# A change to a kernel

A Trainium2 kernel in Tile for eight cores. Each change is traced through the code before it is run; then its result is given, and at the end why.

## The inputs

From the reference program:

~~~python
D_MODEL = 1024
BATCH = 1
SEQ = 512
DEPTH = 2
N_MIXERS = 2
N_A_LAYERS = (DEPTH + N_MIXERS - 1) // N_MIXERS
N_B_LAYERS = DEPTH // N_MIXERS
A_HEADS = D_MODEL // 128
A_DHEAD = D_MODEL // (2 * A_HEADS)
A_VDIM = 2 * A_DHEAD
Q_BLOCK = 128
R_HEADS = max(4, D_MODEL // 256)
R_DK = D_MODEL // R_HEADS
R_DV = 2 * R_DK
CHUNK = 128
D_FF = 4 * D_MODEL
PLE_DIM = 256
EPS = 1e-6
kernel_name = "hybrid_diffattn_retnet_sqrelu_ple"
_drawn_inputs = setup_float32
def setup_float32(seed: int = 0) -> dict:
    key = jax.random.key(0)
    ks = jax.random.split(key, 24)
    f32 = jnp.float32
    def nrm(k, shape, scale):
        return jax.random.normal(k, shape, f32) * scale
    def gain(k, shape):
        return 1.0 + 0.02 * jax.random.normal(k, shape, f32)
    return {
        "x": nrm(ks[0], (BATCH, SEQ, D_MODEL), 1.0),
        "p": nrm(ks[1], (DEPTH, BATCH, SEQ, PLE_DIM), 1.0),
        "norm_mix": gain(ks[2], (DEPTH, D_MODEL)),
        "norm_mlp": gain(ks[3], (DEPTH, D_MODEL)),
        "norm_pe": gain(ks[4], (DEPTH, D_MODEL)),
        "a_w_qkv": nrm(ks[5], (N_A_LAYERS, D_MODEL, 3 * D_MODEL), D_MODEL ** -0.5),
        "a_w_o": nrm(ks[6], (N_A_LAYERS, A_HEADS * A_VDIM, D_MODEL), (A_HEADS * A_VDIM) ** -0.5),
        "a_g_q": gain(ks[7], (N_A_LAYERS, A_DHEAD)),
        "a_g_k": gain(ks[8], (N_A_LAYERS, A_DHEAD)),
        "a_lam_q1": nrm(ks[9], (N_A_LAYERS, A_DHEAD), 0.1),
        "a_lam_k1": nrm(ks[10], (N_A_LAYERS, A_DHEAD), 0.1),
        "a_lam_q2": nrm(ks[11], (N_A_LAYERS, A_DHEAD), 0.1),
        "a_lam_k2": nrm(ks[12], (N_A_LAYERS, A_DHEAD), 0.1),
        "a_g_sub": gain(ks[13], (N_A_LAYERS, A_VDIM)),
        "r_w_in": nrm(ks[14], (N_B_LAYERS, D_MODEL, 2 * R_HEADS * R_DK + 2 * R_HEADS * R_DV), D_MODEL ** -0.5),
        "r_w_out": nrm(ks[15], (N_B_LAYERS, R_HEADS * R_DV, D_MODEL), (R_HEADS * R_DV) ** -0.5),
        "r_g_gn": gain(ks[16], (N_B_LAYERS, R_DV)),
        "mlp_w1": nrm(ks[17], (DEPTH, D_MODEL, D_FF), D_MODEL ** -0.5),
        "mlp_w2": nrm(ks[18], (DEPTH, D_FF, D_MODEL), 0.5 * D_FF ** -0.5),
        "pe_w_up": nrm(ks[19], (DEPTH, PLE_DIM, D_MODEL), PLE_DIM ** -0.5),
        "pe_w_gate": nrm(ks[20], (DEPTH, D_MODEL, D_MODEL), D_MODEL ** -0.5),
    }
def setup_float32(seed=0):
    import zlib
    import numpy as np
    out = dict(_drawn_inputs(seed))
    spreads = {}
    factors = {'norm_mlp': 4.381,
     'norm_pe': 64.0,
     'a_g_q': 3.969,
     'a_g_k': 4.388,
     'a_lam_q1': 4.81,
     'a_lam_k1': 8.0,
     'a_g_sub': 3.858,
     'r_g_gn': 58.29,
     'a_lam_q2': 8.0,
     'a_lam_k2': 8.0}
    for name, (base, spread) in spreads.items():
        noise = np.random.default_rng([zlib.crc32(name.encode()), seed]).standard_normal(out[name].shape)
        drawn = base * np.exp(spread * noise) if base else spread * noise
        out[name] = __import__('jax').numpy.asarray(drawn.astype(out[name].dtype))
    for name, factor in factors.items():
        out[name] = (out[name] * factor).astype(out[name].dtype)
    return out
def setup_inputs():
    return {k: jnp.asarray(v).astype(jnp.bfloat16) for k, v in setup_float32(0).items()}
~~~

## The kernel

This version passes the check below. Parts that the changes do not touch are left out, as marked.

~~~python
import math
from contextlib import ExitStack
import concourse.bass as bass
from concourse import mybir
from concourse.kernels.custom_comms.operand import DstId, remote_transfer
from concourse.kernels.custom_comms.subchip_allgather import plan
from concourse.libnrt import TRN2_NUM_CORES_PER_NODE, PhysicalAddress
from concourse.masks import make_identity
AF = mybir.ActivationFunctionType
OP = mybir.AluOpType
BF = mybir.dt.bfloat16
F32 = mybir.dt.float32
F32R = mybir.dt.float32r
ALL = [list(range(8))]
EPS = 1e-6
SHARD = ("core_a", "core_b", "hbm")
def input_shard_spec():
    return {
        "mlp_w1": (None, None, SHARD),
        "mlp_w2": (None, SHARD, None),
    }
def kernel(tc, ins, outs):
    nc = tc.nc
    out = outs[0]
    x, p_in = ins["x"], ins["p"]
    with (
        tc.sbuf_pool(name="const", bufs=1) as cp,
        tc.sbuf_pool(name="weights", bufs=1) as wp,
        tc.sbuf_pool(name="comm", bufs=1) as mp,
        tc.sbuf_pool(name="work", bufs=1) as kp,
        tc.sbuf_pool(name="small", bufs=2) as sp,
        tc.psum_pool(name="ps", bufs=1) as pp,
    ):
        def bank(dtype=F32, shape=(128, 512)):
            return pp.tile(list(shape), dtype, name="bk", tag="bk", bufs=7)
        def stat_bank():
            return pp.tile([128, 64], F32, name="stb", tag="stb", bufs=1)
        ph = ExitStack()
        hp_ = ph.enter_context(tc.sbuf_pool(name="ph1", bufs=1))
        sp_pid = nc.sync.partition_id()
        act_pid = nc.scalar.partition_id()
        dve_pid = nc.vector.partition_id()
        SYNC = mybir.DependencyInfo(mybir.DependencyClass.Sync, mybir.DependencyReason.DATA)
        def wload(dst, src, after=None):
            d = nc.sync.dma_start(out=dst, in_=src)
            if after is not None:
                tc.add_manual_dep(d.ins, after.ins.name, SYNC, reason="weights load window")
# ... lines 48 to 51 left out
        scr = wp.tile([128, 8, 1024], BF, name="scr", tag="big", bufs=4)
# ... lines 53 to 56 left out
        xo = hp_.tile([64, 1024], BF, name="xo")
        wsrc = ins["a_w_qkv"][0].rearrange("(k p) c -> p k c", p=128)
        for j in (1, 0, 2):
            nc.sync.dma_start(out=wqkv[j], in_=wsrc[:, :, bass.ds(sp_pid * 128 + j * 1024, 128)])
        ident = cp.tile([128, 128], BF, name="ident")
        make_identity(nc, ident[:])
        slopes = cp.tile([128, 8], F32, name="slopes")
        lgs = cp.tile([128, 8], F32, name="lgs")
        for h in range(8):
            nc.gpsimd.memset(slopes[:, h:h + 1], 2.0 ** (-(h + 1)))
            nc.gpsimd.memset(lgs[:, h:h + 1], math.log(1.0 - 2.0 ** (-5 - h // 2)))
        io = hp_.tile([128, 512], F32, name="io")
        nc.gpsimd.iota(io[:], pattern=[[1, 512]], base=-511, channel_multiplier=0,
                       allow_small_or_imprecise_dtypes=True)
        cmask = cp.tile([128, 128], BF, name="cmask")
        nc.gpsimd.memset(cmask[:], 0.0)
        nc.gpsimd.affine_select(out=cmask[:], in_=cmask[:], pattern=[[-1, 128]], compare_op=OP.is_ge,
                                fill=-1.0e30, base=0, channel_multiplier=1)
        io2 = hp_.tile([128, 544], F32, name="io2")
        nc.gpsimd.iota(io2[:], pattern=[[1, 544]], base=-32, channel_multiplier=-1,
                       allow_small_or_imprecise_dtypes=True)
        koff = cp.tile([128, 1], F32, name="koff")
        for g in range(4):
            nc.gpsimd.memset(koff[32 * g:32 * g + 32, :], -32.0 * g)
        vrow0 = cp.tile([16, 128], BF, name="vrow0")
        nc.scalar.dma_start(out=vrow0[:], in_=ins["norm_mix"][:, :].rearrange("l (k p) -> (l k) p", p=128))
        vrow = cp.tile([64, 128], BF, name="vrow")
        nc.vector.memset(vrow[:], 0.0)
        lam4 = cp.tile([128, 4, 64], BF, name="lam4")
        for c in range(2):
            nc.gpsimd.dma_start(out=vrow[49:50, c * 64:(c + 1) * 64], in_=ins["a_g_q"][:, :])
            nc.gpsimd.dma_start(out=vrow[50:51, c * 64:(c + 1) * 64], in_=ins["a_g_k"][:, :])
        nc.gpsimd.dma_start(out=vrow[48:49, :], in_=ins["a_g_sub"][:, :])
        for j, nm in enumerate(("norm_mlp", "norm_pe")):
            nc.sync.dma_start(out=vrow[(j + 1) * 16:(j + 2) * 16, :],
                              in_=ins[nm][:, :].rearrange("l (k p) -> (l k) p", p=128))
        for e in range(2):
            nc.sync.dma_start(out=vrow[51 + e:52 + e, :],
                              in_=ins["r_g_gn"][0:1, bass.ds((sp_pid % 2) * 256 + e * 128, 128)])
        hT = wp.tile([128, 8, 512], F32R, name="hT", tag="big", bufs=4)
        def rows(ap):
            return ap.rearrange("(k p) c -> p k c", p=128)
        def load_big(dst, src, nk, after=None):
            for k in range(0, nk, 2):
                wload(dst[:, k:k + 2, :], src[:, k:k + 2, :], after)
        def new_big(name):
            return wp.tile([128, 8, 1024], BF, name=name, tag="big", bufs=4)
        w1, w2, wg, wu = [None] * 2, [None] * 2, [None] * 2, [None] * 2
        def load_w1(i, after=None):
            w1[i] = wp.tile([128, 8, 512], BF, name=f"w1_{i}", tag="w1")
            load_big(w1[i], rows(ins["mlp_w1"][i]), 8, after)
        def load_w2(i, after=None):
            w2[i] = wp.tile([128, 4, 1024], BF, name=f"w2_{i}", tag="w2")
            load_big(w2[i], rows(ins["mlp_w2"][i]), 4, after)
        def load_wu(i, after=None):
            wu[i] = wp.tile([128, 2, 1024], BF, name=f"wu_{i}", tag="wu")
            load_big(wu[i], rows(ins["pe_w_up"][i]), 2, after)
        isrc = rows(ins["r_w_in"][0])
        osrc = rows(ins["r_w_out"][0])
        wo = new_big("wo")
        for j, nm in enumerate(("a_lam_q1", "a_lam_k1", "a_lam_q2", "a_lam_k2")):
            nc.sync.dma_start(out=lam4[:, j, :], in_=ins[nm][0].partition_broadcast(128))
        load_big(wo, rows(ins["a_w_o"][0]), 8)
        nc.sync.dma_start(out=xo[:], in_=x[0, bass.ds(sp_pid * 64, 64), :])
        po = [hp_.tile([64, 256], BF, name=f"po{i}") for i in range(2)]
        for i in range(2):
            nc.sync.dma_start(out=po[i][:], in_=p_in[i, 0, bass.ds(sp_pid * 64, 64), :])
        load_w1(0)
        load_wu(0)
        load_w2(0)
        wg[0] = new_big("wg_0")
        gsrc = rows(ins["pe_w_gate"][0])
        load_big(wg[0][:, 0:2, :], gsrc[:, 0:2, :], 2)
        nc.scalar.preload_act_table_set("natural_log_exp_and_others")
        ones = cp.tile([128, 128], BF, name="ones")
        nc.vector.memset(ones[:], 1.0)
        ones2 = cp.tile([128, 128], BF, name="ones2")
        nc.vector.memset(ones2[:], 0.0)
        nc.vector.memset(ones2[0:64, 0:64], 1.0)
        nc.vector.memset(ones2[64:128, 64:128], 1.0)
        zeros = cp.tile([128, 128], BF, name="zeros")
        nc.vector.memset(zeros[:], 0.0)
        onesr = cp.tile([1, 128], F32R, name="onesr")
        nc.vector.tensor_copy(onesr[:], ones[0:1, :])
        one11 = cp.tile([1, 1], F32, name="one11")
        nc.vector.memset(one11[:], 1.0)
        eps_t = cp.tile([128, 1], F32, name="eps_t")
        nc.vector.memset(eps_t[:], EPS)
        one_t = cp.tile([128, 1], F32, name="one_t")
        nc.vector.memset(one_t[:], 1.0)
        leps = cp.tile([1, 1], F32, name="leps")
        nc.vector.memset(leps[:], math.log(256 * EPS))
        dtab = cp.tile([128, 544], F32, name="dtab")
        xb = [mp.tile([128, 8, 64], BF, name=f"xb{i}") for i in range(2)]
        xall = mp.tile([128, 4, 8, 2, 64], BF, name="xall")
        xh = [mp.tile([128, 8, 32], BF, name=f"xh{h}") for h in range(2)]
        xr = [mp.tile([128, 8, 8, 32], BF, name=f"xr{h}") for h in range(2)]
        oT = mp.tile([128, 512], BF, name="oT")
        oall = mp.tile([128, 8, 64], BF, name="oall")
        PIECES = [[(0, 4), (4, 4)], [(0, 4), (4, 2), (6, 2)]]
        part = [[mp.tile([128, 8, n * 32], BF, name=f"part{h}{q}") for q, (_, n) in enumerate(PIECES[h])]
                for h in range(2)]
        rsb = [[mp.tile([128, 8, n * 32], BF, name=f"rsb{h}{q}") for q, (_, n) in enumerate(PIECES[h])]
               for h in range(2)]
        qk_all = [mp.tile([128, 2, 2, 256], BF, name=f"qk_all{h}") for h in range(2)]
        rs_own = [mp.tile([128, 32], F32, name=f"rs_own{h}") for h in range(2)]
        rs_all = [mp.tile([128, 8, 32], F32, name=f"rs_all{h}") for h in range(2)]
        ssT = mp.tile([128, 512], BF, name="ssT")
        ssall = mp.tile([128, 8, 64], BF, name="ssall")
        zT = [mp.tile([128, 512], BF, name=f"zT{e}") for e in range(2)]
        zall = [mp.tile([128, 8, 64], BF, name=f"zall{e}") for e in range(2)]
# ... lines 168 to 170 left out
        with tc.collective(replica_groups=ALL, shared_outs=shared, sems=nsem) as cc:
            free = list(cc.sems)
            def gather(dst, src, pat):
                s = free.pop()
                inc = cc.remote_dma_broadcast_einops(dst, src, remote_sem=s, repeat=pat)
                cc.wait_inc(s, inc, acquire=[dst])
            def pair_gather(dst, src):
                s = free.pop()
                for arm in tc.SwitchCoreId([mybir.EngineType.Pool], n=TRN2_NUM_CORES_PER_NODE):
                    me = plan(2, 0)[arm.pa.phys]
                    sends = []
                    for w in me.writes:
                        pa = PhysicalAddress.from_phys(w.dst)
                        sends.append(remote_transfer(dst_ids=[DstId(rid=pa.rid, pnc=pa.pnc)], dma_engine_mask=w.engines,
                                                     remote_sem=s.sem, src=src, dst=dst[:, me.rank]))
                    cc.remote_dma_fused(sends)
                cc.wait_inc(s, 16, acquire=[dst])
            def scatter(dst, src, pat):
                s = free.pop()
                inc = cc.remote_dma_broadcast_einops(dst, src, remote_sem=s, rearrange=pat)
                cc.wait_inc(s, inc, acquire=[dst])
            def warm_pe(n):
                b = bank(F32, (128, 4, 128))
                for w in range(n):
                    mm_ = nc.tensor.matmul(b[:], zeros[:], zeros[:].unsqueeze(1).to_broadcast([128, 4, 128]),
                                           start=w == 0, stop=w == n - 1)
                return mm_
            warm_pe(4)
            xss = kp.tile([128, 4], F32, name="xss")
            def square_x(t, eng):
                if eng is nc.vector:
                    nc.vector.scalar_tensor_tensor(out=part[0][0][:].rearrange("p a b -> p (a b)"), in0=xt[t], scalar=1.0,
                                                   in1=xt[t], op0=OP.mult, op1=OP.mult, accum_out=xss[:, t:t + 1])
                else:
                    nc.scalar.activation(out=scr[:, 7, :], in_=xt[t], func=AF.Square, accum_out=xss[:, t:t + 1])
            slope = cp.tile([128, 1], F32, name="slope")
            nc.vector.tensor_copy(slope[:], slopes[:, bass.ds(dve_pid, 1)])
            lg = cp.tile([128, 1], F32, name="lg")
# ... lines 209 to 212 left out
            gps = bank(BF, (128, 16))
            nc.tensor.transpose(gps[:], vrow0[:], ident[0:16, 0:16])
            gv0 = cp.tile([128, 16], F32, name="gv0")
            nc.vector.tensor_copy(gv0[:], gps[:])
            square_x(0, nc.scalar)
            for t in range(4):
                ts = slice(t * 128, (t + 1) * 128)
                for ks, copy in ((range(0, 4), nc.vector.tensor_copy), (range(4, 8), nc.scalar.copy)):
                    tp = bank(BF, (128, 4, 128))
                    for k in ks:
                        nc.tensor.transpose(tp[:, k % 4, :], xt[t][:, k * 128:(k + 1) * 128], ident[:])
                    copy(hT[:, ks.start:ks.stop, ts], tp[:])
            square_x(1, nc.scalar)
# ... lines 226 to 228 left out
            gv = cp.tile([128, 64], F32, name="gv")
# ... lines 230 to 232 left out
            def fold_qkv(j):
                for eng, a, b in ((nc.vector, 0, 2), (nc.gpsimd, 5, 6), (nc.vector, 2, 5), (nc.gpsimd, 6, 8)):
                    w = hp_.tile([128, b - a, 128], F32R, name=f"wf{j}{a}", tag=f"wf{j > 0}{a}")
                    eng.tensor_tensor(out=w[:], in0=wqkv[j][:, a:b, :],
                                      in1=gmix(0)[:, a:b].unsqueeze(2).to_broadcast([128, b - a, 128]), op=OP.mult)
                    for k in range(a, b):
                        wf[j, k] = w[:, k - a, :]
            KS = (0, 1, 5, 2, 3, 4, 6, 7)
            def qkv_mm(ps, j, ks):
                for k in ks:
                    nc.tensor.matmul(ps[:], wf[j, k], hT[:, k, :], start=k == KS[0], stop=k == KS[-1])
            lprod = cp.tile([128, 2, 64], F32, name="lprod")
            lam4v = lam4[:].rearrange("p (a b) d -> p a b d", b=2)
            lsum = cp.tile([128, 2], F32, name="lsum")
            lexp = cp.tile([128, 2], F32, name="lexp")
            nlam = cp.tile([128, 1], F32, name="nlam")
            xln = kp.tile([128, 4], F32, name="xln")
            xrs = kp.tile([128, 4], F32, name="xrs")
            xms = kp.tile([128, 4], F32, name="xms")
            dms = hp_.tile([128, 4, 128], BF, name="dms")
# ... lines 253 to 259 left out
            def load_win(j, k, after=None):
                c0 = ((sp_pid >> 1) * 256 + (sp_pid % 2) * 1024, sp_pid * 256 + 4096, sp_pid * 256 + 2048)[j]
                o = (0, 512, 256)[j]
                wload(win[:, k:k + 4, o:o + 256], isrc[:, k:k + 4, bass.ds(c0, 256)], after)
            win_chunks = [(j, k) for j in range(3) for k in (0, 4)]
            for t in range(4):
                nc.vector.tensor_scalar(out=dms[:, t, :], in0=ident[:], scalar1=xms[:, t:t + 1], scalar2=64 * EPS,
                                        op0=OP.mult, op1=OP.mult)
            fold_qkv(2)
            gsub = cp.tile([128, 1], F32, name="gsub")
            gq = cp.tile([128, 1], F32, name="gq")
            gk = gv[:, 50:51]
            def load_pT():
                pts = []
                for i in range(2):
                    pps = bank(BF, (128, 2, 64))
                    for k in range(2):
                        nc.tensor.transpose(pps[:, k, :], po[i][:, k * 128:(k + 1) * 128], ident[0:64, 0:64])
                    t = kp.tile([128, 2, 64], BF, name=f"pT{i}")
                    nc.vector.tensor_copy(t[:], pps[:])
                    pts.append(t)
                return pts
            def times_gain(res, g, name, sl=slice(0, 8)):
                t = kp.tile([128, 8, 64], F32, name=name, tag="xg", bufs=2)
                n = sl.stop - sl.start
                nc.gpsimd.tensor_tensor(out=t[:, sl, :], in0=res[:, sl, :],
                                        in1=g[:, sl].unsqueeze(2).to_broadcast([128, n, 64]), op=OP.mult)
                return t
            qps, sqs, ssp, qkl, qk = ({} for _ in range(5))
            def qk_proj(j, ks):
                if j not in qps:
                    qps[j] = bank()
                qkv_mm(qps[j], j, ks)
            def qk_square(j):
                sqs[j] = sp.tile([128, 512], BF, name="sq")
                nc.scalar.activation(out=sqs[j][:], in_=qps[j][:], func=AF.Square)
            def qk_stat(j, parts=(0, 1)):
                if j not in ssp:
                    ssp[j] = bank()
                if 0 in parts:
                    nc.tensor.matmul(ssp[j][:], ones[:], dms[:].rearrange("p a b -> p (a b)"), start=True, stop=False)
                if 1 in parts:
                    nc.tensor.matmul(ssp[j][:], ones2[:], sqs[j][:], start=False, stop=True)
            def qk_rsqrt(j, sl):
                if j not in qkl:
                    qkl[j] = hp_.tile([128, 512], F32, name=f"qkl{j}")
                nc.scalar.activation(out=qkl[j][:, sl], in_=ssp[j][:, sl], func=AF.Ln, scale=1.0 / 64)
                nc.scalar.activation(out=qkl[j][:, sl], in_=qkl[j][:, sl], func=AF.Exp, scale=-0.5)
            def qk_scale(j, sl):
                if j not in qk:
                    qk[j] = hp_.tile([128, 512], F32R, name=f"qk{j}")
                nc.vector.scalar_tensor_tensor(out=qk[j][:, sl], in0=qps[j][:, sl], scalar=gq[:, 0:1] if j == 0 else gk,
                                               in1=qkl[j][:, sl], op0=OP.mult, op1=OP.mult)
            v = hp_.tile([128, 4, 128], BF, name="v")
            B3, B210 = slice(384, 512), slice(0, 384)
            qk_proj(1, KS)
            qk_square(1)
            nc.gpsimd.tensor_tensor(out=lprod[:], in0=lam4v[:, :, 0, :], in1=lam4v[:, :, 1, :], op=OP.mult)
            nc.gpsimd.tensor_scalar(out=io2[:], in0=io2[:], scalar1=koff[:, 0:1], scalar2=None, op0=OP.add)
            qk_proj(0, KS[:4])
            qk_stat(1)
            qk_proj(0, KS[4:])
            qk_rsqrt(1, slice(0, 512))
            qk_square(0)
            qk_stat(0, (0,))
            vtp = bank()
            qkv_mm(vtp, 2, KS[0:2])
            qk_stat(0, (1,))
            vps = stat_bank()
            nc.tensor.matmul(vps[:], vrow[:], ident[0:64, 0:64], start=True, stop=True)
            nc.vector.tensor_copy(gv[:], vps[:])
            nc.vector.tensor_scalar(out=gq[:], in0=gv[:, 49:50], scalar1=0.125, scalar2=None, op0=OP.mult)
            nc.vector.tensor_scalar(out=gsub[:], in0=gv[:, 48:49], scalar1=0.8, scalar2=None, op0=OP.mult)
            qk_rsqrt(0, B3)
            qk_rsqrt(0, B210)
            nc.vector.reduce_sum(lsum[:], lprod[:], axis=mybir.AxisListType.X)
            nc.scalar.activation(out=lexp[:], in_=lsum[:], func=AF.Exp)
            qkv_mm(vtp, 2, KS[2:])
            vt = hp_.tile([128, 512], BF, name="vt")
            nc.scalar.copy(vt[:], vtp[:])
            aT = hp_.tile([128, 4, 512], BF, name="aT")
            xres = kp.tile([128, 8, 64], F32, name="xres0", tag="xres", bufs=2)
            nms = hp_.tile([128, 8], F32, name="nms")
            sums = hp_.tile([128, 8], F32, name="sums")
            rc = hp_.tile([128, 8], F32, name="rc")
            es, dg = {}, {}
            def score_mm(qb):
                n = (qb + 1) * 128
                pss = [bank() for _ in range(2)]
                for c in range(2):
                    nc.tensor.matmul(pss[c][:, 0:n], qk[0][c * 64:c * 64 + 64, qb * 128:(qb + 1) * 128],
                                     qk[1][c * 64:c * 64 + 64, 0:n], start=True, stop=True)
                return pss
            def softmax(qb, pss):
                n = (qb + 1) * 128
                for c in range(2):
                    i = qb * 2 + c
                    s_ = hp_.tile([128, n], F32, name=f"s{i}", tag="sneg", bufs=3)
                    nc.vector.tensor_tensor_reduce(out=s_[:], in0=pss[c][:, 0:n], in1=sbias[:, 512 - n:512], scale=-1.0,
                                                   scalar=3.0e38, op0=OP.add, op1=OP.min, accum_out=nms[:, i:i + 1])
                    e = hp_.tile([128, n], BF, name=f"e{i}")
                    nc.scalar.activation(out=e[:], in_=s_[:], func=AF.Exp, scale=-1.0, bias=nms[:, i:i + 1],
                                         accum_out=sums[:, i:i + 1])
                    es[i] = e
            def diag_scales(qb, n):
                i = qb * 2
                nc.vector.reciprocal(out=rc[:, i:i + n], in_=sums[:, i:i + n])
                nc.vector.tensor_scalar(out=rc[:, i + 1:i + n:2], in0=rc[:, i + 1:i + n:2], scalar1=nlam[:, 0:1],
                                        scalar2=None, op0=OP.mult)
            def diags(qb, n):
                i = qb * 2
                for c in (2, 3, 0, 1)[-n:]:
                    d = hp_.tile([128, 128], BF, name=f"dg{i + c}", tag="dg", bufs=8)
                    nc.vector.tensor_scalar(out=d[:], in0=ident[:], scalar1=rc[:, i + c:i + c + 1], scalar2=None,
                                            op0=OP.mult)
                    dg[i + c] = d
            def combine(qb):
                tp = bank(F32, (128, 4, 128))
                for kb in range(qb + 1):
                    for c in range(2):
                        nc.tensor.matmul(tp[:, kb, :], es[qb * 2 + c][:, kb * 128:(kb + 1) * 128], dg[qb * 2 + c][:],
                                         start=c == 0, stop=c == 1)
                cp_ = nc.scalar.copy if qb >= 1 else nc.vector.tensor_copy
                cp_(aT[:, 0:qb + 1, qb * 128:(qb + 1) * 128], tp[:, 0:qb + 1, :])
            def weighted(qb, po_):
                for kb in range(qb + 1):
                    nc.tensor.matmul(po_[:, (qb % 2) * 128:(qb % 2) * 128 + 128], v[:, kb, :],
                                     aT[:, kb, qb * 128:(qb + 1) * 128], start=kb == 0, stop=kb == qb)
            qk_scale(1, slice(0, 512))
            qk_scale(0, B3)
            qk_scale(0, slice(256, 384))
            p3 = score_mm(3)
            softmax(3, p3)
            p2 = score_mm(2)
            vp = bank(BF, (128, 4, 128))
            for t in range(4):
                nc.tensor.transpose(vp[:, t, :], vt[:, t * 128:(t + 1) * 128], ident[:])
            qk_scale(0, slice(0, 256))
            softmax(2, p2)
            nc.vector.scalar_tensor_tensor(out=nlam[:], in0=lexp[:, 1:2], scalar=-0.2, in1=lexp[:, 0:1],
                                           op0=OP.add, op1=OP.subtract)
            diag_scales(3, 2)
            diags(3, 2)
            p1 = score_mm(1)
            p0 = score_mm(0)
            softmax(1, p1)
            softmax(0, p0)
            warm_pe(8)
            diag_scales(2, 2)
            diags(2, 2)
            nc.vector.tensor_tensor(out=v[:], in0=vp[:], in1=xrs[:].unsqueeze(2).to_broadcast([128, 4, 128]),
                                    op=OP.mult)
            diag_scales(1, 2)
            diags(1, 2)
            diag_scales(0, 2)
            diags(0, 2)
            for qb in (3, 2, 1, 0):
                combine(qb)
            poh = [bank(F32, (128, 256)) for _ in range(2)]
            for h in (1, 0):
                weighted(2 * h + 1, poh[h])
                weighted(2 * h, poh[h])
            osq, oss, ol, orr = {}, {}, {}, {}
            xops = bank(BF, (128, 8, 64))
            for k in range(8):
                nc.tensor.transpose(xops[:, k, :], xo[:, k * 128:(k + 1) * 128], ident[0:64, 0:64])
            for h in (1, 0):
                osq[h] = hp_.tile([128, 256], BF, name=f"osq{h}")
                nc.scalar.activation(out=osq[h][:], in_=poh[h][:], func=AF.Square)
                oss[h] = bank(F32, (128, 256))
                nc.tensor.matmul(oss[h][:], ones[:], osq[h][:], start=True, stop=True)
            mm_ = warm_pe(6)
            for h in (1, 0):
                ol[h] = hp_.tile([128, 256], F32, name=f"ol{h}")
                nc.scalar.activation(out=ol[h][:], in_=oss[h][:], func=AF.Ln, scale=1.0 / 128, bias=eps_t[:, 0:1])
            for h in (1, 0):
                orr[h] = hp_.tile([128, 256], F32, name=f"orr{h}")
                nc.scalar.activation(out=orr[h][:], in_=ol[h][:], func=AF.Exp, scale=-0.5)
                nc.vector.scalar_tensor_tensor(out=oT[:, h * 256:(h + 1) * 256], in0=poh[h][:], scalar=gsub[:, 0:1],
                                               in1=orr[h][:], op0=OP.mult, op1=OP.mult)
            nc.vector.tensor_copy(xres[:], xops[:])
            xg = times_gain(xres, gmlp(0), "xg0")
            scatter(oall[:], oT[:], "R p (S t) -> S p R t")
            load_big(wg[0][:, 2:4, :], gsrc[:, 2:4, :], 2, mm_)
            pT = load_pT()
            nc.scalar.activation(out=dtab[:], in_=io2[:], func=AF.Exp, scale=lg[:, 0:1])
            nc.gpsimd.tensor_scalar(out=io2[:], in0=io2[:], scalar1=0.0, scalar2=None, op0=OP.is_ge)
            nc.gpsimd.tensor_tensor(out=dtab[:], in0=dtab[:], in1=io2[:], op=OP.mult)
            warm_pe(1)
            HALF = [slice(0, 32), slice(32, 64)]
            def project_out(nk, lhs, rhs, xres, xg, g, xb_t, name, pre=None, loads=None):
                banks = [bank(F32, (128, 2, 64)) for _ in range(4)]
                if pre is not None:
                    for q in range(4):
                        nc.tensor.matmul(banks[q][:].rearrange("p a b -> p (a b)"), zeros[:], ident[:],
                                         start=True, stop=False, skip_group_check=True)
                        for mm in range(2):
                            for k in pre:
                                mm_ = nc.tensor.matmul(banks[q][:, mm, :], lhs(k, q * 2 + mm), rhs(k),
                                                       start=False, stop=False, skip_group_check=True)
                                if loads is not None:
                                    loads(mm_)
                nr = kp.tile([128, 8, 64], F32, name=name, tag="xres", bufs=2)
                ks = [k for k in range(nk) if pre is None or k not in pre]
# ... lines 464 to 479 left out
            def own_logs(st, n, name):
                l = kp.tile([128, n], F32, name=name, tag=f"ownl{n}", bufs=2)
                nc.scalar.activation(out=l[:], in_=st, func=AF.Ln, scale=1.0 / 1024, bias=eps_t[:, 0:1])
                return l
            def stat_mm(st, sq, ks):
                for k in ks:
                    nc.tensor.matmul(st, ones[:], sq[:, k, :], start=k == 0, stop=k == 7)
            def bc(ap, n, w=32):
                return ap.unsqueeze(1).to_broadcast([128, n, w])
            def gbc(g, n, w=32):
                return g.unsqueeze(2).to_broadcast([128, n, w])
            def up_proj(i, g):
# ... lines 492 to 496 left out
                t = kp.tile([128, 8, 64], F32, name=f"up{i}", tag="up", bufs=2)
# ... lines 498 to 500 left out
                tg = kp.tile([128, 8, 64], F32, name=f"upg{i}", tag="up", bufs=2)
                nc.gpsimd.tensor_tensor(out=tg[:], in0=t[:], in1=gbc(g, 8, 64), op=OP.mult)
                return t, tg
            def mlp_ple(i, xres, gnext, send, hook, warm, xnext, tail):
# ... lines 505 to 507 left out
                sq = sp.tile([128, 8, 64], BF, name="sqo")
                nc.scalar.activation(out=sq[:], in_=xres[:], func=AF.Square)
                def xk(k, h):
                    return xall[:, k // 2, :, k % 2, HALF[h]]
                hh = [[], []]
                def relu2(h, m, ps):
                    split = h == 0 and m == 3
                    rl = hp_.tile([128, 256], F32 if split else BF, name="rlf" if split else "rl", bufs=1 if split else 2)
                    nc.scalar.activation(out=rl[:], in_=ps[:], func=AF.Relu)
                    t = hp_.tile([128, 256], BF, name=f"h{h}{m}")
                    if split:
                        nc.scalar.activation(out=t[:], in_=rl[:], func=AF.Square)
                    else:
                        nc.vector.scalar_tensor_tensor(out=t[:], in0=ps[:], scalar=0.0, in1=rl[:], op0=OP.max,
                                                       op1=OP.mult)
                    hh[h].append(t)
                hp = [bank(F32, (128, 256)) for _ in range(4)]
                for q in range(4):
                    for m in range(4):
                        for k in (2 * q, 2 * q + 1):
                            mm_ = nc.tensor.matmul(hp[m][:], w1[i][:, k, m * 128:(m + 1) * 128], xk(k, 0),
                                                   start=k == 0, stop=k == 7)
                    hook(("a", q), mm_)
                for m in range(4):
                    relu2(0, m, hp[m])
                st = stat_bank()
                stat_mm(st[:], sq, range(8))
                def ffn_in(m):
                    ps = bank(F32, (128, 256))
                    for k in range(8):
                        mm_ = nc.tensor.matmul(ps[:], w1[i][:, k, m * 128:(m + 1) * 128], xk(k, 1),
                                               start=k == 0, stop=k == 7)
                    relu2(1, m, ps)
                    hook(("b", m), mm_)
                ffn_in(0)
                l = own_logs(st[:], 64, f"lm{i}")
                rs2 = kp.tile([128, 64], F32, name=f"rs2_{i}", tag="rs2")
                nc.scalar.activation(out=rs2[:], in_=l[:], func=AF.Exp, scale=-1.0)
                def ffn_out(h, m):
                    ps = bank(F32, (128, 8, 32))
                    for f in range(4):
                        mm_ = nc.tensor.matmul(ps[:], w2[i][:, f, m * 128:(m + 1) * 128], hh[h][f][:],
                                               start=f == 0, stop=f == 3)
                    q = next(q for q, (m0, n) in enumerate(PIECES[h]) if m0 <= m < m0 + n)
                    m0, n = PIECES[h][q]
                    dst = part[h][q][:].rearrange("p s (m t) -> p s m t", t=32)[:, :, m - m0, :]
                    if m % 2 == 0:
                        nc.scalar.copy(dst, ps[:])
                    else:
                        nc.vector.tensor_copy(dst, ps[:])
                    if m == m0 + n - 1:
                        scatter(rsb[h][q][:], part[h][q][:], "R p S f -> S p R f")
                    hook((h, m), mm_)
                def own(name, dtype=F32):
                    return [hp_.tile([128, 8, 32], dtype, name=f"{name}{h}") for h in range(2)]
                nr, nb, sq2 = own("nr"), own("nb", BF), own("sq2", BF)
                nrg = own("nrg") if gnext is not None else nr
                def reduce_piece(h, qs):
# ... lines 566 to 576 left out
                    tmp = hp_.tile([128, 4, 32], F32, name="mtmp", bufs=2)
# ... lines 578 to 585 left out
                def gate_piece(h, m0, n):
                    if m0 == 0:
                        z[h] = bank(F32, (128, 8, 32))
                        zst[h] = stat_bank()
                        nc.tensor.matmul(z[h][:].rearrange("p a b -> p (a b)"), zeros[:], hh[0][0][:],
                                         start=True, stop=False, skip_group_check=True)
                    stat_mm(zst[h][:, 0:32], sq2[h], range(m0, m0 + n))
                    for m in range(8):
                        for k in range(m0, m0 + n):
                            nc.tensor.matmul(z[h][:, m, :], wg[i][:, k, m * 128:(m + 1) * 128], nb[h][:, k, :],
                                             start=False, stop=k == 7, skip_group_check=True)
                rp = [None, None]
                def gate_norm(h):
                    l = own_logs(zst[h][:, 0:32], 32, f"lp{i}{h}")
                    rp[h] = kp.tile([128, 32], F32, name=f"rp{i}{h}", tag=f"rp{h}")
                    nc.scalar.activation(out=rp[h][:], in_=l[:], func=AF.Exp, scale=-0.5)
# ... lines 602 to 616 left out
                def gate_apply(h, j):
                    sl = slice(4 * j, 4 * j + 4)
                    gu = hp_.tile([128, 4, 32], F32, name=f"gu{j}")
                    nc.vector.tensor_tensor(out=gu[:], in0=sg[h][:, sl, :], in1=upg[:, sl, HALF[h]], op=OP.mult)
                    nc.vector.tensor_tensor(out=xh[h][:, sl, :], in0=gu[:], in1=nrg[h][:, sl, :], op=OP.add)
                    if gnext is not None:
                        send(h, j)
                def next_residual(h):
                    if gnext is not None:
                        t = hp_.tile([128, 8, 32], F32, name="gu2")
                        nc.vector.tensor_tensor(out=t[:], in0=sg[h][:], in1=up[:, :, HALF[h]], op=OP.mult)
                        nc.vector.tensor_tensor(out=xnext[:, :, HALF[h]], in0=t[:], in1=nr[h][:], op=OP.add)
# ... lines 629 to 646 left out
                gate_apply(0, 1)
                for m in range(4 if last else 2, 8):
                    ffn_out(1, m)
                if last:
# ... lines 651 to 665 left out
                    for j in range(2):
                        sl = slice(4 * j, 4 * j + 4)
                        gu = hp_.tile([128, 4, 32], F32, name=f"gu{j}")
# ... lines 669 to 672 left out
                        send(1, j)
                else:
                    next_residual(0)
                    tail(0)
# ... lines 677 to 686 left out
                    next_residual(1)
            xres = project_out(8, lambda k, m: wo[:, k, m * 128:(m + 1) * 128], lambda k: oall[:, k, :],
                               xres, xg, gmlp(0), xb[0], "xres1")
            ph.close()
            hp_ = ph.enter_context(tc.sbuf_pool(name="ph2", bufs=1, reuse_waits="tile"))
            wout = [new_big("wout0"), None]
            late = []
            def stage(nk, alloc, src, step=2):
                box = []
                for k in range(0, nk, step):
                    late.append((box, alloc, src, k, step))
            def feed(mm_, n=1):
                for _ in range(min(n, len(late))):
                    box, alloc, src, k, step = late.pop(0)
                    if not box:
                        box.append(alloc())
                    wload(box[0][:, k:k + step, :], src[:, k:k + step, :], mm_)
            def alloc_into(lst, j, shape, name, tag):
                def f():
                    lst[j] = wp.tile(shape, BF, name=name, tag=tag, **({"bufs": 4} if tag == "big" else {}))
                    return lst[j]
                return f
            stage(8, lambda: wout[0], osrc[:, 0:8, :])
            stage(8, alloc_into(wout, 1, [128, 8, 1024], "wout1", "big"), osrc[:, 8:16, :])
            stage(8, alloc_into(w1, 1, [128, 8, 512], "w1_1", "w1"), rows(ins["mlp_w1"][1]), 4)
            stage(2, alloc_into(wu, 1, [128, 2, 1024], "wu_1", "wu"), rows(ins["pe_w_up"][1]))
            stage(4, alloc_into(w2, 1, [128, 4, 1024], "w2_1", "w2"), rows(ins["mlp_w2"][1]))
            rest = late
            late = []
            stage(8, alloc_into(wg, 1, [128, 8, 1024], "wg_1", "big"), rows(ins["pe_w_gate"][1]))
            late, last_w = rest, late
            def hook0(ev, mm_):
                if ev == ("a", 0):
                    load_big(wg[0][:, 4:8, :], gsrc[:, 4:8, :], 4, mm_)
                    for j, k in win_chunks:
                        load_win(j, k, mm_)
                if ev in (("b", 1), ("b", 2), ("b", 3), (1, 0)):
                    feed(mm_)
            def send0(h, j):
                gather(xr[h][:, 4 * j:4 * j + 4], xh[h][:, 4 * j:4 * j + 4, :], "R p k t -> S p k R t")
            erow = hp_.tile([1, 8, 64], F32R, name="erow")
            qk_own = [hp_.tile([128, 2, 256], BF, name=f"qk_own{h}") for h in range(2)]
            rcs = kp.tile([128, 4], F32, name="rcs")
            g2 = [hp_.tile([128, 8, 64], F32, name=f"g2{e}") for e in range(2)]
            sd = hp_.tile([128, 4, 512], BF, name="sd")
            rv = hp_.tile([128, 4, 256], BF, name="rv")
            rsq = [hp_.tile([128, 8, 32], BF, name=f"rsq{h}") for h in range(2)]
            def ret_square(h):
                nc.scalar.activation(out=rsq[h][:], in_=xres[:, :, HALF[h]], func=AF.Square)
            def ret_stats(h):
                st = bank(F32, (128, 64))
                stat_mm(st[:, 0:32], rsq[h], range(8))
                l = own_logs(st[:, 0:32], 32, f"l1{h}")
                nc.scalar.activation(out=rs_own[h][:], in_=l[:], func=AF.Exp, scale=-0.5)
                gather(rs_all[h][:], rs_own[h][:], "R p t -> S p R t")
            def ret_qk(h, ps, cs, j):
                for c in cs:
                    for k in range(4 * j, 4 * j + 4):
                        mm_ = nc.tensor.matmul(ps[c][:], win[:, k, c * 128:(c + 1) * 128], xr[h][:, k],
                                               start=k == 0, stop=k == 7)
                    if h == 0:
                        feed(mm_)
            def ret_pair(h, ps):
                copy = nc.scalar.copy if h == 0 else nc.vector.tensor_copy
                copy(qk_own[h][:, 0, :], ps[0][:].rearrange("p a b -> p (a b)"))
                nc.vector.tensor_copy(qk_own[h][:, 1, :], ps[1][:].rearrange("p a b -> p (a b)"))
                pair_gather(qk_all[h][:], qk_own[h][:])
            def ret_rs(h):
# ... lines 755 to 759 left out
                rc0 = kp.tile([128, 2], F32, name=f"rc0{h}")
# ... lines 761 to 763 left out
                erl = hp_.tile([1, 8, 32], F32, name="erl")
                nc.scalar.activation(out=erl[:], in_=rs_all[h][0:1], func=AF.Ln)
                nc.scalar.activation(out=erow[:, :, HALF[h]], in_=erl[:], func=AF.Exp, scale=-2.0, bias=leps[:, 0:1])
            def ret_gates(h):
                gt, gc = ([hp_.tile([128, 8, 32], F32, name=f"{n}{e}") for e in range(2)] for n in ("gt", "gc"))
                for e in range(2):
                    ps = bank(F32, (128, 8, 32))
                    for k in range(8):
                        mm_ = nc.tensor.matmul(ps[:], win[:, k, (4 + e) * 128:(5 + e) * 128], xr[h][:, k],
                                               start=k == 0, stop=k == 7)
                    if h == 1:
                        feed(mm_)
                    nc.vector.tensor_tensor(out=gt[e][:], in0=ps[:], in1=rs_all[h][:], op=OP.mult)
                    nc.vector.tensor_scalar(out=gc[e][:], in0=gt[e][:], scalar1=-44.0, scalar2=None, op0=OP.max)
                return gt, gc
            def ret_silu(h, gt, gc):
                gs = [hp_.tile([128, 8, 32], F32, name=f"gs{e}") for e in range(2)]
                for e in range(2):
                    nc.scalar.activation(out=gc[e][:], in_=gc[e][:], func=AF.Exp, scale=-1.0)
                for e in range(2):
                    nc.scalar.activation(out=gc[e][:], in_=gc[e][:], func=AF.Ln, bias=one_t[:, 0:1])
                for e in range(2):
                    nc.scalar.activation(out=gs[e][:], in_=gc[e][:], func=AF.Exp, scale=-1.0)
                    nc.gpsimd.tensor_tensor(out=g2[e][:, :, HALF[h]], in0=gs[e][:], in1=gt[e][:], op=OP.mult)
            def ret_scores(h, g):
                n = 512 - g * 256
                ps = bank()
                pv = ps[:, 0:n].rearrange("p (r h t) -> p r h t", h=2, t=32)
                for c in range(2):
                    for i in range(2):
                        mm_ = nc.tensor.matmul(pv[:, :, i, :], qk_all[h][:, 1, c, g * 128:(g + 1) * 128],
                                               qk_all[i][:, 0, c, g * 128:256].rearrange("p (r t) -> p r t", t=32),
                                               start=c == 0 and i == 0, stop=c == 1 and i == 1, skip_group_check=True)
                if h == 0:
                    feed(mm_)
                nc.vector.scalar_tensor_tensor(out=sd[:, 2 * h + g, g * 256:512], in0=ps[:, 0:n],
                                               scalar=rcs[:, 2 * h + g:2 * h + g + 1],
                                               in1=dtab[:, 32 * (1 - h):32 * (1 - h) + n], op0=OP.mult, op1=OP.mult)
            def ret_v(h, g):
                ps = bank(F32, (128, 256))
                for k in range(8):
                    mm_ = nc.tensor.matmul(ps[:], xr[h][:, k, 4 * g:4 * g + 4, :].rearrange("p a b -> p (a b)"),
                                           win[:, k, 256:512], start=k == 0, stop=k == 7)
                if h == 0:
                    nc.vector.tensor_copy(rv[:, 2 * h + g, :], ps[:])
                else:
                    nc.scalar.copy(rv[:, 2 * h + g, :], ps[:])
            def ret_tail(n):
                if n == 0:
                    ret_square(0)
                    qkps.extend(bank(F32, (128, 8, 32)) for _ in range(2))
                    ret_qk(0, qkps, range(2), 0)
                elif n == 1:
                    ret_qk(0, qkps, range(2), 1)
                    ret_pair(0, qkps)
                elif n == 2:
                    ret_stats(0)
            qkps = []
            xple = kp.tile([128, 8, 64], F32, name="xple", tag="xres", bufs=2)
# ... lines 823 to 848 left out
            for e in range(2):
# ... lines 850 to 853 left out
                sq = sp.tile([128, 512], BF, name="sq")
# ... lines 855 to 865 left out
            hs = hp_.tile([128, 4, 64], F32, name="hs")
            sv = ssall[:].rearrange("p (h b) t -> p h b t", b=2)
            nc.vector.tensor_tensor(out=hs[:], in0=sv[:, :, 0, :], in1=sv[:, :, 1, :], op=OP.add)
            hl = hp_.tile([128, 4, 64], F32, name="hl")
            nc.scalar.activation(out=hl[:], in_=hs[:], func=AF.Ln, scale=1.0 / 512)
            hf = hp_.tile([128, 4, 64], F32, name="hf")
            nc.scalar.activation(out=hf[:], in_=hl[:], func=AF.Exp, scale=-0.5)
            zn = [hp_.tile([128, 8, 64], BF, name=f"zn{e}") for e in range(2)]
# ... lines 874 to 879 left out
            xres = project_out(16, lambda k, m: wout[k // 8][:, k % 8, m * 128:(m + 1) * 128],
                               lambda k: zn[k % 2][:, k // 2, :], xres, xg, gmlp(1), xb[1], "xres4",
                               pre=range(0, 16, 2), loads=lambda i: feed(i, len(late)))
            def hook1(ev, mm_):
                if ev == ("a", 0):
                    late.extend(last_w)
                    feed(mm_, len(late))
            osel = out[0].rearrange("(r h t) (j c) -> h j t r c", h=2, t=32, c=256)
            def send1(h, j):
                yp = bank(BF, (128, 256))
                for m in range(4 * j, 4 * j + 4):
                    p0 = 32 * (m // 2)
                    nc.tensor.transpose(yp[p0:p0 + 32, (m % 2) * 128:(m % 2) * 128 + 128], xh[h][:, m, :], ident[:])
                ps = slice(64 * j, 64 * j + 64)
                nc.scalar.copy(yb[h][ps, :], yp[ps, :])
                yv = xr[h][:].rearrange("p a b c -> p (a b c)").rearrange("p (r c) -> p r c", r=8)
                gather(yv[ps], yb[h][ps, :], "R p c -> S p R c")
                for jj in (2 * j, 2 * j + 1):
                    nc.sync.dma_start(out=osel[h, jj], in_=yv[32 * jj:32 * jj + 32])
# ... lines 899 to 902 left out
~~~

## The check

Each version is built for the chip and then run in the instruction-level simulator with its race detector on. The run must end, and the outputs must be finite and agree with the reference within bounds. A version can fail by a data race, a semaphore race, a deadlock, NaN or inf, wrong values, a read of memory that it has not written, or a refusal by the build. The simulator fills memory that was never written with NaN and refuses most reads of bytes that still belong to an earlier tile. Tile gives a tile its slot at its first write; tiles of one tag take their slots in the order in which the code first writes them, while other ready work may be reordered; a deadlock over slots is found when the kernel is built.

## Change 1, to the kernel above

~~~diff
--- before.py
+++ after.py
@@ -114,9 +114,10 @@
         isrc = rows(ins["r_w_in"][0])
         osrc = rows(ins["r_w_out"][0])
         wo = new_big("wo")
+        load_big(wo[:, 0:4, :], rows(ins["a_w_o"][0])[:, 0:4, :], 4)
         for j, nm in enumerate(("a_lam_q1", "a_lam_k1", "a_lam_q2", "a_lam_k2")):
             nc.sync.dma_start(out=lam4[:, j, :], in_=ins[nm][0].partition_broadcast(128))
-        load_big(wo, rows(ins["a_w_o"][0]), 8)
+        load_big(wo[:, 4:8, :], rows(ins["a_w_o"][0])[:, 4:8, :], 4)
         nc.sync.dma_start(out=xo[:], in_=x[0, bass.ds(sp_pid * 64, 64), :])
         po = [hp_.tile([64, 256], BF, name=f"po{i}") for i in range(2)]
         for i in range(2):
@@ -126,7 +127,6 @@
         load_w2(0)
         wg[0] = new_big("wg_0")
         gsrc = rows(ins["pe_w_gate"][0])
-        load_big(wg[0][:, 0:2, :], gsrc[:, 0:2, :], 2)
         nc.scalar.preload_act_table_set("natural_log_exp_and_others")
         ones = cp.tile([128, 128], BF, name="ones")
         nc.vector.memset(ones[:], 1.0)
@@ -322,14 +322,14 @@
             qk_rsqrt(1, slice(0, 512))
             qk_square(0)
             qk_stat(0, (0,))
-            vtp = bank()
-            qkv_mm(vtp, 2, KS[0:2])
-            qk_stat(0, (1,))
             vps = stat_bank()
             nc.tensor.matmul(vps[:], vrow[:], ident[0:64, 0:64], start=True, stop=True)
             nc.vector.tensor_copy(gv[:], vps[:])
             nc.vector.tensor_scalar(out=gq[:], in0=gv[:, 49:50], scalar1=0.125, scalar2=None, op0=OP.mult)
             nc.vector.tensor_scalar(out=gsub[:], in0=gv[:, 48:49], scalar1=0.8, scalar2=None, op0=OP.mult)
+            vtp = bank()
+            qkv_mm(vtp, 2, KS[0:2])
+            qk_stat(0, (1,))
             qk_rsqrt(0, B3)
             qk_rsqrt(0, B210)
             nc.vector.reduce_sum(lsum[:], lprod[:], axis=mybir.AxisListType.X)
@@ -361,18 +361,21 @@
                     nc.scalar.activation(out=e[:], in_=s_[:], func=AF.Exp, scale=-1.0, bias=nms[:, i:i + 1],
                                          accum_out=sums[:, i:i + 1])
                     es[i] = e
-            def diag_scales(qb, n):
+            def diags(qb):
                 i = qb * 2
-                nc.vector.reciprocal(out=rc[:, i:i + n], in_=sums[:, i:i + n])
-                nc.vector.tensor_scalar(out=rc[:, i + 1:i + n:2], in0=rc[:, i + 1:i + n:2], scalar1=nlam[:, 0:1],
-                                        scalar2=None, op0=OP.mult)
-            def diags(qb, n):
-                i = qb * 2
-                for c in (2, 3, 0, 1)[-n:]:
-                    d = hp_.tile([128, 128], BF, name=f"dg{i + c}", tag="dg", bufs=8)
-                    nc.vector.tensor_scalar(out=d[:], in0=ident[:], scalar1=rc[:, i + c:i + c + 1], scalar2=None,
+                for c in range(2):
+                    dg[i + c] = hp_.tile([128, 128], BF, name=f"dg{i + c}", tag="dg", bufs=8)
+                if qb >= 2:
+                    nc.gpsimd.tensor_scalar(out=dg[i][:], in0=ident[:], scalar1=sums[:, i:i + 1], scalar2=None,
+                                            op0=OP.divide)
+                    nc.gpsimd.tensor_scalar(out=dg[i + 1][:], in0=ident[:], scalar1=nlam[:, 0:1],
+                                            scalar2=sums[:, i + 1:i + 2], op0=OP.mult, op1=OP.divide)
+                else:
+                    nc.vector.reciprocal(out=rc[:, i:i + 2], in_=sums[:, i:i + 2])
+                    nc.vector.tensor_scalar(out=dg[i][:], in0=ident[:], scalar1=rc[:, i:i + 1], scalar2=None,
                                             op0=OP.mult)
-                    dg[i + c] = d
+                    nc.vector.tensor_scalar(out=dg[i + 1][:], in0=ident[:], scalar1=rc[:, i + 1:i + 2],
+                                            scalar2=nlam[:, 0:1], op0=OP.mult, op1=OP.mult)
             def combine(qb):
                 tp = bank(F32, (128, 4, 128))
                 for kb in range(qb + 1):
@@ -398,21 +401,17 @@
             softmax(2, p2)
             nc.vector.scalar_tensor_tensor(out=nlam[:], in0=lexp[:, 1:2], scalar=-0.2, in1=lexp[:, 0:1],
                                            op0=OP.add, op1=OP.subtract)
-            diag_scales(3, 2)
-            diags(3, 2)
+            diags(3)
             p1 = score_mm(1)
             p0 = score_mm(0)
             softmax(1, p1)
             softmax(0, p0)
             warm_pe(8)
-            diag_scales(2, 2)
-            diags(2, 2)
+            diags(2)
             nc.vector.tensor_tensor(out=v[:], in0=vp[:], in1=xrs[:].unsqueeze(2).to_broadcast([128, 4, 128]),
                                     op=OP.mult)
-            diag_scales(1, 2)
-            diags(1, 2)
-            diag_scales(0, 2)
-            diags(0, 2)
+            diags(1)
+            diags(0)
             for qb in (3, 2, 1, 0):
                 combine(qb)
             poh = [bank(F32, (128, 256)) for _ in range(2)]
@@ -440,7 +439,7 @@
             nc.vector.tensor_copy(xres[:], xops[:])
             xg = times_gain(xres, gmlp(0), "xg0")
             scatter(oall[:], oT[:], "R p (S t) -> S p R t")
-            load_big(wg[0][:, 2:4, :], gsrc[:, 2:4, :], 2, mm_)
+            load_big(wg[0][:, 0:2, :], gsrc[:, 0:2, :], 2, mm_)
             pT = load_pT()
             nc.scalar.activation(out=dtab[:], in_=io2[:], func=AF.Exp, scale=lg[:, 0:1])
             nc.gpsimd.tensor_scalar(out=io2[:], in0=io2[:], scalar1=0.0, scalar2=None, op0=OP.is_ge)
@@ -717,7 +716,7 @@
             late, last_w = rest, late
             def hook0(ev, mm_):
                 if ev == ("a", 0):
-                    load_big(wg[0][:, 4:8, :], gsrc[:, 4:8, :], 4, mm_)
+                    load_big(wg[0][:, 2:8, :], gsrc[:, 2:8, :], 6, mm_)
                     for j, k in win_chunks:
                         load_win(j, k, mm_)
                 if ev in (("b", 1), ("b", 2), ("b", 3), (1, 0)):
~~~

### Trace

1. The diff, in order.
   - Hunk 1: the `wo` load (tag `big`) is split into k 0:4 before the four `lam4` DMAs and k 4:8 after them.
   - Hunk 2: the early `wg[0][:, 0:2]` load is removed.
   - Hunk 3: `vps` (tag `stb`, one slot) and the writes of `gv`, `gq` and `gsub` move ahead of `vtp`, its first two k products and `qk_stat(0, (1,))`.
   - Hunk 4: `diag_scales` and `diags(qb, n)` become `diags(qb)`. Blocks 3 and 2 are computed on GpSimd with divide, blocks 1 and 0 on Vector. It touches `rc`, `sums`, `nlam` and tag `dg` (8 slots).
   - Hunk 5: the call sites change.
   - Hunk 6: the load after `scatter(oall...)` now covers `wg[0]` k 0:2 instead of 2:4.
   - Hunk 7: `hook0` loads k 2:8 instead of 4:8.

2. Coverage of `wo`. `load_big` runs `for k in range(0, nk, 2)`. With nk=4 on `wo[:, 0:4, :]`, k=0 and 2 fill 0:2 and 2:4. The second call on `wo[:, 4:8, :]` fills 4:6 and 6:8, with the source sliced by the same bounds. All eight k slices are written once from the matching rows. Slicing a slice of the tile has the same form as the old `wg[0][:, 0:2, :]` argument. `project_out` reads `wo[:, k, ...]` for k 0 to 7, all written.

3. Coverage of `wg[0]`. The late load gives k 0:2 with nk=2. The hook call with nk=6 runs k=0, 2, 4 on `wg[0][:, 2:8, :]`, filling 2:4, 4:6 and 6:8. The union is 0:8. The first consumer is `gate_piece`, which reads `wg[i][:, k, m * 128:...]` for k from m0. It is called inside `mlp_ple`, whose hook `("a", 0)` fires in the first quarter of the first projection, before `hh[0][0]` exists, and `gate_piece` itself uses `hh[0][0]`. So the write is traced before the read and a dependency is recorded.

4. Could the later first write of `wg_0` upset the four `big` slots? The printed tiles of this tag before layer 0's MLP are `scr`, `wo`, `wg_0` and `hT`. The old first-write order was scr, wo, wg_0, hT. The new one is scr, wo, hT, wg_0, since `hT` is first written in the copy loop. Four tiles take four slots in both, so `wg_0` needs no release. `win` is allocated in lines left out, and its printed loads come in `hook0` after the `wg[0]` loads. If it has this tag, it is fifth in both orders and takes the slot of `scr` or `hT`, whose readers are in the attention phase. `wout0`, `wout1` and `wg_1` keep their order. No wait of an earlier instruction on a later one appears.

5. Could the manual edge of the moved `wg[0]` load form a cycle? `after` is `mm_ = warm_pe(6)`, a TensorE instruction. It depends on `zeros` and a bank, not on any DMA queued behind the load. The edge was there before for k 2:4, and the destination k 0:2 now also has its slot at hand by step 4. It closes.

6. Hunk 3 and PSUM. `bank()` tiles in order are qps[1], qps[0], ssp[1], ssp[0], vtp. `vps` belongs to tag `stb`, so the order of the `bk` tag does not move. At the `vps` matmul the group of `ssp[0]` is open (start=True issued, stop pending). The Trainium skill's PSUM page says that a first matmul clears bits only in its own 2 KiB bank. `vps` lies in another tile and bank, so `ssp[0]` keeps its bits, and `qk_stat(0, (1,))` still adds. `vtp` starts at KS[0] and ends at KS[7] with no other start in its bank.

7. Operands of the moved `vps` matmul: `vrow` is set by memset and by DMAs of rows 0 to 52 far above; `ident` also. TensorE may now wait for those DMAs before `vtp`, which only delays it: none of those DMAs waits for TensorE. Readers of `gv` in this stretch are `gq`, `gsub`, and later `qk_scale(1, ...)` through `gk`. All come after the copy. `gq` and `gsub` write `cp` tiles before their readers.

8. Values of the GpSimd diagonals. For qb=3, i=6: `dg[6] = ident / sums[:, 6:7]`, a diagonal of 1/sum, and `dg[7] = (ident * nlam) / sums[:, 7:8]`, a diagonal of nlam/sum. Formerly `rc[:, 7]` was (1/sum)·nlam, and the diagonal took it. These are the same up to rounding. For qb=2, i=4, the same holds with columns 4 and 5. Off-diagonal entries are 0/sum.

9. Can a sum be zero or infinite? `nms` is the minimum of the negated score plus bias over the row, and `e = exp(-s + nms)`. The largest element gives exp(0)=1, so each sum is at least about 1 and at most about 512. Division is finite. With bf16 output both routes round once from fp32.

10. Values of the Vector diagonals. qb=1, i=2: reciprocal writes `rc[:, 2:4]`; dg[2] uses column 2; dg[3] is ident·rc[3]·nlam. qb=0 uses columns 0 and 1. Columns 4 to 7 of `rc` are no longer written; does anyone read them? The only printed readers are in `diags`, in the else branch, at i=2 and i=0. It closes.

11. Legality on GpSimd. `ident`, `sums`, `nlam` and `dg` all lie in SBUF, so the rule against PSUM on GpSimd is kept. Both pointer scalars are fp32 [128,1]. A pointer scalar on GpSimd already occurs in `io2` with `koff`. Is divide an allowed operation there? The Trainium skill does not say for this engine; `OP.divide` as an elementwise operation on the cores is plausible, and this remains a residual risk of a build refusal.

12. Who writes the inputs first? `nlam` is written by the Vector instruction just before `diags(3)`; columns 6 and 7 of `sums` come from the two exp activations of `softmax(3)`, columns 4 and 5 from `softmax(2)`, called before. The writers are on other engines, and both dependencies go through tiles, so semaphores are generated. `sums` columns 0 to 3 are written by ScalarE later while GpSimd may read 4 to 7: disjoint bytes.

13. Slots of `dg`: first writes run 6, 7, 4, 5, 2, 3, 0, 1, eight tiles on eight slots. Both tiles of a pair are made before either is written, and each is then written in order. No reuse occurs, so moving writers between engines cannot hit an earlier tile.

14. Queue cycle? GpSimd holds fold_qkv, lprod, io2, then the four diagonals, then `times_gain` and the scatter. The diagonals wait for ScalarE sums and Vector `nlam`, and `nlam` needs `lsum` from `lprod`, which is earlier in the GpSimd queue. The `v` multiply that frees `vp` sits on Vector and no longer waits behind diagonals of blocks 3 and 2. `combine(3)` waits on GpSimd, and nothing the diagonals need comes after it. No cycle.

15. Weighing. Loads cover every slice once, slot order stays within four, PSUM groups sit in separate banks, and the new arithmetic equals the old. The riskiest new access is the GpSimd read of `sums` and `nlam` with divide. Its ordering closes by the tile writes in `softmax(3)` and the `nlam` instruction just before; only divide's acceptance on that engine is unproven. The forecast is a pass, with a build refusal as the next possibility.

Verdict before the run: it passes the check (chance of passing: 85 in 100).

### Result

The version was refused by the build.

~~~text
AssertionError: tensor_scalar on nc.gpsimd: op0=divide and op1=bypass must each be one of bypass, add, subtract, mult, max, min, is_equal, is_gt, is_ge, is_le, is_lt, the Pool engine's TENSOR_SCALAR op set (neuron-cc: NCC_IXCG966 "Instruction engine check failed (Pool)"; a bit-vector op pair is a Vector-engine-only form there, NCC_IBIR766). not_equal and the bit-vector ops run on nc.vector.tensor_scalar; divide, pow, mod and abs_max on neither engine's tensor_scalar
~~~

## Trying a fix

Step 11 named this risk. `op0=divide`, `op1=bypass` is the `dg[i]` instruction of `diags(3)`; its `dg[i + 1]` partner has the same slip in `op1=OP.divide`. Vector's `tensor_scalar` refuses divide too. The repair must form 1/sum before GpSimd: the Vector `reciprocal` into `rc`, then `OP.mult`.

~~~diff
--- before.py
+++ after.py
@@ -366,11 +366,11 @@
                 for c in range(2):
                     dg[i + c] = hp_.tile([128, 128], BF, name=f"dg{i + c}", tag="dg", bufs=8)
+                nc.vector.reciprocal(out=rc[:, i:i + 2], in_=sums[:, i:i + 2])
                 if qb >= 2:
-                    nc.gpsimd.tensor_scalar(out=dg[i][:], in0=ident[:], scalar1=sums[:, i:i + 1], scalar2=None,
-                                            op0=OP.divide)
-                    nc.gpsimd.tensor_scalar(out=dg[i + 1][:], in0=ident[:], scalar1=nlam[:, 0:1],
-                                            scalar2=sums[:, i + 1:i + 2], op0=OP.mult, op1=OP.divide)
+                    nc.gpsimd.tensor_scalar(out=dg[i][:], in0=ident[:], scalar1=rc[:, i:i + 1], scalar2=None,
+                                            op0=OP.mult)
+                    nc.gpsimd.tensor_scalar(out=dg[i + 1][:], in0=ident[:], scalar1=rc[:, i + 1:i + 2],
+                                            scalar2=nlam[:, 0:1], op0=OP.mult, op1=OP.mult)
                 else:
-                    nc.vector.reciprocal(out=rc[:, i:i + 2], in_=sums[:, i:i + 2])
                     nc.vector.tensor_scalar(out=dg[i][:], in0=ident[:], scalar1=rc[:, i:i + 1], scalar2=None,
                                             op0=OP.mult)
~~~

Both GpSimd instructions now use only mult and bypass, which the message allows, and no printed divide remains. Each block writes its own two columns of `rc` before its readers, so the Vector to GpSimd dependency runs through the tile. The Vector reciprocal waits only for `sums`, as before the change, so no queue cycle arises. No tile is added. The remaining risk is a fault in the moved loads or the moved `vps` that the build refusal hid; it seems small. Chance of passing: 88 in 100.

The patched version passed the check.

The run confirms that the patched version builds and passes, with `OP.mult` accepted in both GpSimd calls; it was not run on a chip. The patch cures the fault for the check. It gives up one part of the change: the reciprocals of blocks 3 and 2 are back on Vector, and their GpSimd diagonals wait for them. The moved loads and the moved `vps` passed together with the rest, so no run tested them alone.

## Why change 1 failed

The rule comes from the build's message: the operations that an engine's `tensor_scalar` accepts form a fixed set, and both slots of the instruction must hold a member of it. Before the change, `diag_scales` took `nc.vector.reciprocal` first, so every diagonal needed only `OP.mult`. That form also keeps 1/sum and nlam/sum up to rounding. The divide is gone rather than hidden from the check.

On a chip. The build refuses this version, so no program exists and nothing reaches a chip.

The trace in hindsight. Step 11 met the deciding line and let it through: "`OP.divide` as an elementwise operation on the cores is plausible". That the cores could divide was taken as grounds for the instruction form accepting it. The printed code gives no list of operations. It does show that every printed GpSimd `tensor_scalar` of the passing kernel uses add or is_ge, and every printed GpSimd `tensor_tensor` uses mult. Divide occurs nowhere in the printed code before the change, so it was the one new operation without any support, and step 15, which wrote that "only divide's acceptance on that engine is unproven" and forecast a pass, should have ranked the refusal first.

Step 4 omits `wqkv` and `xt`, whose allocations are not printed, so its count of four `big` tiles is unproven. Its order is unproven too: the first printed write that names `scr` is in `square_x(0, nc.scalar)`, after the loads of `wo` and the old `wg_0`, so placing `scr` first rests on lines left out. Step 5 takes its slot for `wg[0]` from step 4, so that part is unproven too. The pass of the patched version shows that the slots close, not that this count is right. Step 7 is wrong that DMAs fill rows 0 to 52 of `vrow`: the printed DMAs fill rows 16 to 52, and rows 0 to 15 hold only the memset zeros, which does not affect the result.

To carry over. When a change gives a `tensor_scalar` a new operation or moves it to another engine, check both of its operation slots against that instruction's allowed set on that engine; here the message excludes divide from both GpSimd's and Vector's tensor_scalar, while reciprocal followed by mult builds.
